# A change to a kernel

A Trainium2 kernel in raw Bass. Each change is traced through the code before it is run; then its result is given, and at the end why.

## The inputs

From the reference program:

~~~python
D_MODEL = 1024
BATCH = 1
SEQ = 256
DEPTH = 4
N_MIXERS = 3
N_A = (DEPTH + 2) // 3
N_B = (DEPTH + 1) // 3
N_C = DEPTH // 3
EPS = 1e-6
GM_CHUNK = 128
GM_GROUPS = 8
GM_INNER = 2 * D_MODEL
GM_GROUP_DIM = GM_INNER // GM_GROUPS
MLA_HEADS = 8
MLA_Q_RANK = D_MODEL // 4
MLA_KV_RANK = D_MODEL // 8
MLA_NOPE = 128
MLA_ROPE = 64
MLA_V = 128
ROPE_THETA = 10000.0
ATTN_BLOCK = 128
HG_HEADS = 8
HG_DK = 128
HG_DV = D_MODEL // HG_HEADS
HG_CHUNK = 64
FF_DIM = 2816
CONV_W = 3
DEPTH_2 = 2
D_MIX = D_MODEL
GROUP_DIM = 64
W_A = D_MIX // 4
W_SSD = D_MIX // 2
W_CONF = D_MIX - W_A - W_SSD
A_CONV = 3
SSD_HEAD_DIM = 64
SSD_HEADS = W_SSD // SSD_HEAD_DIM
SSD_GROUPS = 2
SSD_STATE = 128
SSD_CONV = 4
SSD_CHUNK = 128
SSD_XBC = W_SSD + 2 * SSD_GROUPS * SSD_STATE
CONF_KERNEL = 31
IN_COLS = 3 * W_A + W_SSD + SSD_XBC + SSD_HEADS + 2 * W_CONF
D_FF = ((8 * D_MODEL // 3 + 127) // 128) * 128
N_EXPERTS = 8
TOP_K = 2
D_FF_EXPERT = 7 * D_MODEL // 2
MOE_BLOCK = 128
EPS_2 = 1e-5
def setup_inputs(seed=0):
    out = dict(first_inputs(seed))
    for name, value in second_inputs(seed + 1).items():
        if name != "x":
            out[name + "_2"] = value
    return out
def setup_inputs(seed=0):
    import zlib
    import numpy as np
    out = dict(_drawn_inputs(seed))
    spreads = {}
    factors = {'conf_ln_g_2': 3.507,
     'conf_ln_b_2': 4.223,
     'norm_final_2': 8.125,
     'mla_q_norm_g': 3.006,
     'ssd_norm_w_2': 3.172,
     'norm_ffn_2': 2.934}
    for name, (base, spread) in spreads.items():
        noise = np.random.default_rng([zlib.crc32(name.encode()), seed]).standard_normal(out[name].shape)
        drawn = base * np.exp(spread * noise) if base else spread * noise
        out[name] = __import__('jax').numpy.asarray(drawn.astype(out[name].dtype))
    for name, factor in factors.items():
        out[name] = (out[name] * factor).astype(out[name].dtype)
    return out
~~~

## The kernel

This version passes the check below. Parts that the changes do not touch are left out, as marked.

~~~python
from contextlib import ExitStack
import concourse.bass as bass
from concourse import mybir
import numpy as np
F32 = mybir.dt.float32
I32 = mybir.dt.int32
ALU = mybir.AluOpType
ACT = mybir.ActivationFunctionType
AX_X = mybir.AxisListType.X
P = 128
TOK = 256
D = 1024
# ... lines 13 to 26 left out
EXPERTS, EF = 8, 3584
KE = EF // P
UNIT = 32
RANK_UNITS = [4, 2, 2, 3, 2, 3, 2]
TURN = [0, 6, 5, 1, 4, 2, 3, 7]
RANKS = len(RANK_UNITS)
GROUPS = [(0, 1, 2), (3, 4), (5, 6)]
BATCHES = [(0,), (1, 2), (3,), (5,), (4, 6)]
LOOP_UNITS = 2
MORE = [(0, 128), (0, 192), (1, 96), (1, 160), (1, 224), (2, 96), (2, 160), (3, 64), (4, 64), (5, 64), (6, 64)]
ENTRIES = EXPERTS + len(MORE)
UP_CHUNKS = [(4, 512), (4, 512), (4, 512), (2, 256)]
UP_SLOTS, DOWN_SLOTS = 14, 7
SLOTS = UP_SLOTS + DOWN_SLOTS
SLOT = 4096
BUFFERS = 7
# ... lines 43 to 73 left out
class ExpertCounts:
    def __init__(self):
        self.slot, self.made, self.parts, self.bank_made, self.needs, self.number = {}, {}, {}, {}, {}, {}
        slot = made = parts = 0
        bank, held, n = {}, {}, 0
# ... lines 79 to 101 left out
    for kind, i in stages:
# ... lines 103 to 120 left out
def column_layout():
    at, n = {}, 0
# ... lines 123 to 131 left out
        at[name] = n
        n += cols
    return at, n
COL, NCOL = column_layout()
CONST = {"ident": 0, "ones": P, "mean": 3 * P, "tri": 4 * P, "mask": 5 * P, "neg": 13 * P, "sel": 14 * P,
# ... lines 137 to 143 left out
        self.sem = sem
# ... lines 145 to 151 left out
    def wait(self, eng, n=1):
# ... lines 153 to 158 left out
def build(nc, ins, out, stages=STAGES):
# ... lines 160 to 164 left out
    with ExitStack() as ctx:
        def sb(name, shape, dt=F32):
            return ctx.enter_context(nc.sbuf_tensor(name, shape, dt))
        def sem(name):
            return ctx.enter_context(nc.semaphore(name))
        ring = sb("ring", [P, RING, SLAB_TILES * P])
        X = sb("X", [P, KD, TOK])
# ... lines 172 to 176 left out
        R = sb("R", [P, TOK])
        S = sb("S", [P, 2, TOK])
# ... lines 179 to 191 left out
        eps = sb("eps", [P, 2])
        small = sb("small", [P, 64])
# ... lines 194 to 196 left out
        ps = [ctx.enter_context(nc.psum_tensor(f"ps{i}", [P, 512], F32)) for i in range(8)]
# ... lines 198 to 202 left out
        mean = con[:, CONST["mean"]:CONST["mean"] + P]
# ... lines 204 to 267 left out
        moe_ready = [sem(f"moe_ready{b}") for b in range(BUFFERS)]
        moe_used = sem("moe_used")
        up_done = sem("up_done")
        gate_done = sem("gate_done")
        h_made = sem("h_made")
        h_turned = sem("h_turned")
        side_done = sem("side_done")
        side_taken = sem("side_taken")
# ... lines 276 to 281 stand in the diff
        sv_free = Count(sem("sv_free"))
        att_free = sem("att_free")
        hg_squared = Count(sem("hg_squared"))
        hg_gated = Count(sem("hg_gated"))
        y_made = Count(sem("y_made"))
        CREDIT = 4
        freed = {"act": CREDIT, "dve": CREDIT}
        def norm_of(kind, i):
            fresh = kind == "final_2" or (kind, i) == ("gmlp", 0)
            if kind == "final_2":
                return fresh, None, COL["norm_final_2"], None, None
            if kind in ("hybrid", "swiglu", "moe"):
# ... lines 294 to 298 left out
        def run(do):
            for kind, i in stages:
                if kind == "final_1":
                    do["two_norms"]()
                elif kind != "ada" and (kind, i) != ("hybrid", 0):
# ... lines 304 to 335 left out
        y_slot = [B[:, 24:28, :].rearrange("p a c -> p (a c)"), cact[:, :]]
# ... lines 337 to 339 left out
        slot_of = [ring_flat[:, 0:SLOT], ring_flat[:, SLOT:2 * SLOT],
                   B[:, 32:48, :].rearrange("p a t -> p (a t)"), B[:, 48:64, :].rearrange("p a t -> p (a t)"),
                   flat_a[:, KE * P:KE * P + SLOT], HT[:, :, :].rearrange("p a t -> p (a t)"), UW[:, 0:SLOT]]
        squared = [B[:, 4 + 2 * m:6 + 2 * m, :] if m < 2 else B[:, 24 + 2 * m:26 + 2 * m, :] for m in range(4)]
# ... lines 344 to 368 left out
        def slots_before(r, c):
            if isinstance(r, int):
                return counts.slot[r, c]
            return r * SLOTS + (UP_SLOTS if c == "down" else sum(n for n, _ in UP_CHUNKS[:c]))
        def side_before(r):
            return r * LOOP_SIDE + (counts.side - RANKS * LOOP_SIDE)
        def hidden_t(r, f, u, n=1):
            spot = (spots_of[r] if isinstance(r, int) else base_spots)[u]
            return spot[:, f * UNIT:(f + n) * UNIT]
# ... lines 378 to 384 left out
        before, total = {}, dict(freed)
# ... lines 386 to 400 left out
        def _(sp):
            sp.dma_start(cact[:, :], ins["c_rows"]).then_inc(c_ready, 16)
            sp.dma_start(X[:, :, :], ins["x"]).then_inc(in_ready, 16)
            sp.dma_start(vec[:, 0:VEC_FIRST], ins["vectors"][:, 0:VEC_FIRST]).then_inc(vec_ready, 16)
            sp.dma_start(con[:, 0:CONST_FIRST], ins["constants"][:, 0:CONST_FIRST]).then_inc(con_ready, 16)
            first_pairs = ins["w_ada"][0:ADA_FIRST].rearrange("(q k) p c -> k p q c", q=2)
            parts = 0
            for k in range(KD):
                sp.dma_start(B[:, 8 * k:8 * k + 8, :].rearrange("p (q a) t -> p q (a t)", q=2), first_pairs[k])\
                  .then_inc(ada_first[k], 16)
                lo, hi = FIRST_PARTS[parts]
                if hi == k + 1:
                    sp.dma_start(ring[:, :, lo * 256:hi * 256],
# ... lines 414 to 416 left out
            for name, use in order:
                n, tiles = SLABS[name]
                g0 = first_slab[(name, use)]
                src = ins["w_" + name]
                s = 0
                if name == "hy_in":
                    sp.wait_ge(slab_done, g0 - RING)
                    sp.dma_start(dtw[:, :], ins["w_dt"][use]).then_inc(dt_ready, 16)
                if (name, use) == ("gm_in", 1):
                    sp.dma_start(wsbs[:, :], ins["spatial"][:, 1, :]).then_inc(spatial_ready, 16)
                if g0 == 0:
                    sp.dma_start(flat_c, src[RING]).then_inc(w_ready[0], 16)
                    for b in range(1, RING):
                        sp.wait_ge(slab_done, b + 1)
                        sp.dma_start(ring[:, b, 0:tiles * P], src[RING + b]).then_inc(w_ready[b], 16)
                    sp.dma_start(wsbs[:, :], ins["spatial"][:, 0, :]).then_inc(spatial_ready, 16)
                    sp.dma_start(vec[:, VEC_FIRST:NCOL], ins["vectors"][:, VEC_FIRST:NCOL]).then_inc(vec_rest, 16)
                    s = 2 * RING
                rounds = (n - s) // RING
                if rounds > 1:
                    with sp.Fori(0, rounds) as i:
                        for b in range(RING):
                            g = g0 + s + b
                            sp.wait_ge(slab_done, i * RING + (g - RING + 1))
                            sp.dma_start(ring[:, g % RING, 0:tiles * P],
                                         src[i * RING + (use * n + s + b)]).then_inc(w_ready[g % RING], 16)
                    s += rounds * RING
                if g0 == 0:
                    sp.dma_start(con[:, CONST_FIRST:NCONST], ins["constants"][:, CONST_FIRST:NCONST]).then_inc(con_rest, 16)
                    sp.dma_start(posi[:, :], ins["positions"]).then_inc(positions_ready, 16)
                for t in range(s, n):
                    g = g0 + t
                    sp.wait_ge(slab_done, g - RING + 1)
                    sp.dma_start(ring[:, g % RING, 0:tiles * P], src[use * n + t])\
                      .then_inc(w_ready[g % RING], 16)
            def slots(r, c, e):
                at = slots_before(r, c)
                first, count = (UP_SLOTS, DOWN_SLOTS) if c == "down" else (sum(n for n, _ in UP_CHUNKS[:c]), UP_CHUNKS[c][0])
                for j in range(count):
                    n = first + j
                    b = (at + j) % BUFFERS if isinstance(r, int) else n % BUFFERS
                    if not isinstance(r, int) or at + j >= BUFFERS:
                        sp.wait_ge(moe_used, at + (j - BUFFERS + 1))
                    elif at + j == BUFFERS - 2:
                        sp.wait_ge(plan_ready, 2)
# ... lines 462 to 468 stand in the diff
                chosen = {r: sp.value_load(plan_i[0:1, TURN[r]:TURN[r] + 1], min_val=0, max_val=EXPERTS - 1) for r in group}
                for r, c in expert_order():
                    if r in group:
                        slots(r, c, chosen[r])
            sp.wait_ge(plan_ready, 2)
            end = sp.value_load(plan_i[0:1, ENTRIES:ENTRIES + 1], min_val=EXPERTS, max_val=ENTRIES)
            with sp.Fori(RANKS, end) as r:
                e = sp.value_load(plan_i[0:1, bass.ds(r, 1)], min_val=0, max_val=EXPERTS - 1)
                for c in (0, 1, 2, 3, "down"):
                    slots(r, c, e)
            h_ready.wait(sp, h_total - KD)
            for m in range(4):
                h_ready.wait(sp, 2)
                sp.dma_start(out[:, 2 * m:2 * m + 2, :], H[:, 2 * m:2 * m + 2, :]).then_inc(out_done, 16)
            sp.wait_ge(out_done, 64)
# ... lines 484 to 501 left out
        def _(pe):
# ... lines 503 to 511 left out
            def pair(bank, slot, src, n=TOK):
                for j in range(2):
                    for k in range(KD):
                        last = mm(bank[:, j * n:(j + 1) * n], ring[:, slot, k * 256 + j * P:k * 256 + j * P + P],
                                  src[:, k, :], start=(k == 0), stop=(k == KD - 1))
                return last
            def pair_as_made(bank, slot):
                for j in range(2):
                    for k in range(KD):
                        if j == 0:
                            h_ready.wait(pe)
                        last = mm(bank[:, j * TOK:(j + 1) * TOK], ring[:, slot, k * 256 + j * P:k * 256 + j * P + P],
                                  H[:, k, :], start=(k == 0), stop=(k == KD - 1))
                return last
            def first_product(sec, shifted, sums):
# ... lines 527 to 529 left out
                for j in range(2):
                    bank = ps[5 * j]
# ... lines 532 to 567 left out
            def gemm_deep(sec, src, kt, per_tile, tile_wait):
# ... lines 569 to 571 left out
                for m in range(4):
                    if m >= 2:
                        pe.wait_ge(free_dve, before[sec]["dve"] + m - 1)
                    for j in range(2):
                        bank = ps[7][:, 0:TOK] if m == 3 and j else ps[4 + m % 2][:, j * TOK:(j + 1) * TOK]
                        for part in range(per_tile):
                            g = g0 + s
                            slab_wait(g)
                            for k in range(per_slab):
# ... lines 581 to 583 left out
                                last = mm(bank, ring[:, g % RING, k * P:(k + 1) * P], src[:, kk, :],
# ... lines 585 to 587 left out
            def gemm_out(sec, src, tile_wait=None):
                g0 = first_slab[sec]
                for m in range(4):
                    slab_wait(g0 + m)
                    if tile_wait is None and m == 0:
                        banks_back(sec)
                    elif tile_wait is not None:
                        pe.wait_ge(free_act, before[sec]["act"] - 3 + m)
                    for j in range(2):
                        bank = ps[7][:, 0:TOK] if m == 3 and j else ps[m][:, j * TOK:(j + 1) * TOK]
                        for k in range(KD):
                            if tile_wait is not None and m == 0 and j == 0:
                                tile_wait(k)
                            last = mm(bank, ring[:, (g0 + m) % RING, k * 256 + j * P:k * 256 + j * P + P],
                                      src[:, k, :], start=(k == 0), stop=(k == KD - 1))
# ... lines 603 to 609 left out
            def token_sums(col, tiles, wait=lambda n: None, bank=6):
                for n, tile in enumerate(tiles):
                    wait(n)
                    for t in range(2):
                        last = mm(ps[bank][:, col + t:col + t + 1], tile[:, t * P:(t + 1) * P], mean[:, 0:1],
                                  start=n + t == 0, stop=n == len(tiles) - 1 and t == 1)
                return last
            def last_sums(m):
                for k in (2 * m, 2 * m + 1):
                    for t in range(2):
                        last = mm(ps[5][:, t:t + 1], squared[m][:, k % 2, t * P:(t + 1) * P], mean[:, 0:1],
                                  start=k + t == 0, stop=k == KD - 1 and t == 1)
                return last
            def spread_roots():
                diag_made.wait(pe)
                for t in range(2):
                    last = mm(ps[6][:, (2 + t) * P:(3 + t) * P], ones, dg[:, t, :], start=True, stop=True)
                last.then_inc(spread_done.sem, 1)
            def summed(bank=6):
                token_sums(0, [S[:, 0, :]], lambda n: sq_ready.wait(pe), bank).then_inc(stat_done.sem, 1)
            def norm(kind, i):
                _, shift, _, _, _ = norm_of(kind, i)
                if kind == "moe":
                    return
                if early(kind, i):
                    first_product(first_section(kind, i), shift is not None, summed)
# ... lines 636 to 639 left out
                elif kind == "final_2":
# ... lines 641 to 863 left out
            def hybrid(i):
# ... lines 865 to 920 left out
                def outputs():
                    diff_made.skip(pe, 1)
                    dve_pe.wait(pe)
                    for q in range(4):
                        bank, c = ps[5 + 2 * (q // 2)], (q % 2) * TOK
# ... lines 926 to 946 left out
                def conf_sums():
                    dve_pe.wait(pe)
                    token_sums(0, [A[:, 4, :], A[:, 5, :]], bank=7).then_inc(pe_act.sem, 1)
# ... lines 950 to 964 left out
                for m in range(4):
# ... lines 966 to 968 left out
                    for j in range(2):
                        bank = ps[7][:, 0:TOK] if m == 3 and j else ps[m][:, j * TOK:(j + 1) * TOK]
# ... lines 971 to 981 left out
            def moe(_):
# ... lines 983 to 989 left out
                banks_back("moe")
# ... lines 991 to 1006 left out
                def slot_ready(r, n):
                    if isinstance(r, int):
                        pe.wait_ge(moe_ready[n % BUFFERS], 16 * (n // BUFFERS + 1))
                    else:
                        pe.wait_ge(moe_ready[n % BUFFERS], r * (16 * SLOTS // BUFFERS) + 16 * (n // BUFFERS + 1))
                def bank_back(kind, which, part):
                    pe.wait_ge(side_taken, counts.needs[kind, which, part])
                def gather(r, loop=False):
                    nu = LOOP_UNITS if loop else units_of(r)
                    pe.wait_ge(put_done, r + 1)
                    for half in range((nu + 1) // 2):
                        if loop:
                            pe.wait_ge(side_taken, side_before(r - 1))
                        else:
                            bank_back("gather", r, half)
                        for u in range(2 * half, min(2 * half + 2, nu)):
                            for t in range(2):
                                for g in range(4):
                                    last = mm(ps[6 + half][g * UNIT:(g + 1) * UNIT, (u % 2) * TOK:(u % 2 + 1) * TOK],
                                              place[:, t, u * UNIT:(u + 1) * UNIT], h_tok[:, t, g * TOK:(g + 1) * TOK],
                                              start=(t == 0 and u % 2 == 0),
                                              stop=(t == 1 and (u % 2 == 1 or u == nu - 1)))
                        last.then_inc(side_done, 1)
                def flip(b, r=None):
                    if r is None:
                        pe.wait_ge(gates_put, b + 1)
                        bank_back("flip", b, 0)
                    else:
                        pe.wait_ge(gates_put, r + (len(BATCHES) - RANKS + 1))
                        pe.wait_ge(side_taken, side_before(r) + 1)
# ... lines 1037 to 1039 left out
                def scatter(b, r=None):
                    last_round = max(BATCHES[b]) if r is None else r
                    if r is None:
                        pe.wait_ge(side_taken, counts.number["flip", b, 0] + 1)
                    else:
# ... lines 1045 to 1050 stand in the diff
                            pe.wait_ge(side_taken, side_before(r) + (m + 1))
                        for j in range(2):
                            o = (2 * m + j) * P
                            last = mm(ps[7 - m % 2][:, j * TOK:(j + 1) * TOK], y_slot[flip_of[b]][:, o:o + P],
                                      gplace_t[flip_of[b]], start=True, stop=True)
                        last.then_inc(side_done, 1)
                        if r is not None and m:
                            pe.wait_ge(last_squared, r * 4 + m)
                            last_sums(m - 1)
                    if r is not None:
                        pe.wait_ge(last_squared, r * 4 + 4)
                        last_sums(3).then_inc(last_summed, 1)
                def side(step):
                    for kind, which in SIDE.get(step, []):
                        {"gather": gather, "flip": flip, "scatter": scatter}[kind](which)
                def up(r, c):
                    nu, loop = units_of(r), not isinstance(r, int)
                    hg = gathered[1] if loop else gathered[tokens_of[r]]
                    slots, width = UP_CHUNKS[c]
                    per = KD // slots
                    n = sum(k for k, _ in UP_CHUNKS[:c]) if loop else counts.slot[r, c]
                    for j in range(slots):
                        slot_ready(r, n)
                        slot = slot_of[n % BUFFERS]
                        for u in range(nu):
                            if not loop and c == 0 and j == 0 and u % 2 == 0:
                                pe.wait_ge(side_taken, counts.number["gather", r, u // 2] + 1)
                            if j == 0 and loop and c == 0 and u == 0:
                                pe.wait_ge(h_made, made_before(r, 0))
                            elif j == 0 and loop and c:
                                pe.wait_ge(h_made, made_before(r, c - 1) + (u + 1))
                            elif j == 0 and not loop and counts.bank_made[r, c][u]:
                                pe.wait_ge(h_made, counts.bank_made[r, c][u])
                            for i in range(per):
                                k = j * per + i
                                for g in range(4):
                                    last = mm(ps[u][g * UNIT:(g + 1) * UNIT, 0:width],
                                              hg[:, u * TOK + k * UNIT:u * TOK + (k + 1) * UNIT],
                                              slot[:, (4 * i + g) * width:(4 * i + g + 1) * width],
                                              start=(k == 0), stop=(k == KD - 1))
                            if u == nu - 1:
                                last.then_inc(moe_used, 1)
                            elif j == slots - 1:
                                last.then_inc(up_done, 1)
                        n += 1
                        if not loop and j == 1:
                            side((r, c))
                def down(r):
                    nu, loop = units_of(r), not isinstance(r, int)
                    n = UP_SLOTS if loop else counts.slot[r, "down"]
# ... lines 1101 to 1114 stand in the diff
                                    last = mm(ps[bank0 + u // 2][g * UNIT:(g + 1) * UNIT, (u % 2) * TOK:(u % 2 + 1) * TOK],
                                              hidden_t(r, f, u),
                                              slot[:, i * D + g * TOK:i * D + (g + 1) * TOK],
                                              start=(f == 0 and u % 2 == 0),
                                              stop=(f == KE - 1 and (u % 2 == 1 or u == nu - 1)))
                        last.then_inc(moe_used, 1)
                        n += 1
                        if not loop and q == 1:
                            side((r, "down"))
                        if loop and q == 1:
                            gather(r + 1, True)
                            flip(0, r)
                gather(0)
                for r, c in expert_order():
                    if c == "down":
                        down(r)
# ... lines 1131 to 1135 left out
                with pe.Fori(RANKS, end) as r:
                    pe.wait_ge(side_taken, side_before(r - 1) + 1)
                    for c in range(len(UP_CHUNKS)):
                        up(r, c)
                    down(r)
                    scatter(0, r)
            pe.wait_ge(con_ready, 16)
            run({"norm": norm, "two_norms": two_norms, "ada": lambda _: None, "gmlp": gmlp, "ffn": ffn, "mla": mla, "hgrn": hgrn,
                 "hybrid": hybrid, "swiglu": swiglu, "moe": moe})
        @block.scalar
        def _(act):
# ... lines 1147 to 1173 left out
            def root(dst, src, n, e=0):
                return af(dst, src, ACT.Sqrt, bias=eps[:, e:e + 1], scale=1.0 / n)
            def tiles(buf, m0=0):
                return lambda m: buf[:, bass.ds(m * 2 + m0, 2), :].rearrange("p a t -> p (a t)")
            def norm(kind, i):
                _, shift, _, _, _ = norm_of(kind, i)
                if kind == "final_2":
                    act.wait_ge(last_summed, ends[0])
                else:
                    stat_done.wait(act)
                af(small[:, 24:26], ps[5 if kind in ("moe", "final_2") else 6][:, 0:2], ACT.Sqrt, bias=eps[:, 0:1] if shift is not None else eps[:, 1:2])\
                    .then_inc(root_done.tick(), 1)
                if (kind, i) == ("gmlp", 0):
                    dve_act.wait(act)
                    for k in range(KD):
                        act.wait_ge(ada_used, 2 * k + 2)
                        af(mod[:, k:k + 1], mod[:, k:k + 1], ACT.Identity, bias=V("ada_b", k))
                        step(af(acol[:, k:k + 1], mod[:, KD + k:KD + k + 1], ACT.Identity, bias=gcol[:, k:k + 1],
                                scale=V("mix_g", k)))
                        dve_act.wait(act)
                        af(H[:, k, :], T[:, k, :], ACT.Identity, bias=mod[:, k:k + 1], scale=acol[:, k:k + 1])\
                            .then_inc(h_ready.sem, 1)
                elif shift is not None:
                    for k in range(KD):
                        dve_act.wait(act)
                        af(H[:, k, :], T[:, k, :], ACT.Identity, bias=mod[:, shift + k:shift + k + 1])\
                            .then_inc(h_ready.sem, 1)
            def two_norms():
                stat_done.skip(act, 1)
                dve_act.wait(act)
                af(small[:, 24:26], small[:, 24:26], ACT.Sqrt)
                af(small[:, 28:30], small[:, 26:28], ACT.Sqrt, bias=eps[:, 1:2]).then_inc(root_done.tick(), 1)
            def ada(_):
# ... lines 1207 to 1209 left out
                af(T[:, 4:8, :], X[:, 4:8, :], ACT.Square).then_inc(act_done.tick(), 1)
# ... lines 1211 to 1240 left out
            def ffn(i):
# ... lines 1242 to 1244 left out
                def one(m, b, i4):
# ... lines 1246 to 1250 left out
                    src = first if isinstance(m, int) and m == 0 else ps[b % 4]
                    for half in range(2):
                        c = m * 8 + (COL["ff_conv"] + i * KF * 8 + half * 4)
                        ins = af(C[:, b % 4, half, :], src[:, half * TOK:(half + 1) * TOK], ACT.Identity,
                                 bias=vec[:, bass.ds(c + 3, 1)], scale=vec[:, bass.ds(c + 2, 1)])
# ... lines 1256 to 1283 left out
            def mla(_):
# ... lines 1285 to 1290 left out
                af(B[:, 2, :], ps[1][:, 0:TOK], ACT.Square).then_inc(latent_squared.tick(), 1)
# ... lines 1292 to 1337 left out
            def hgrn(_):
# ... lines 1339 to 1358 left out
                def take(n):
# ... lines 1360 to 1364 left out
                    else:
                        L = LEVELS[n]
                        for lo in range(0, P, 2 * L):
                            for b in range(4):
                                src = ps[4 + b][lo:lo + L, :].rearrange("p (h t c) -> p h t c", t=2, c=P)
# ... lines 1370 to 1406 left out
                for b in range(4):
                    pe_done.wait(act)
                    ins = af(B[:, 16 + 2 * b:18 + 2 * b, :].rearrange("p a t -> p (a t)"), ps[4 + b][:, :], ACT.Ln,
                             bias=eps[:, 0:1], scale=1.0 / P)
# ... lines 1411 to 1415 left out
            def hybrid(i):
                sec, g0 = ("hy_in", i), first_slab[("hy_in", i)]
                d0 = before[sec]["dve"]
                def last_taps(t, k0):
                    act.wait_ge(slab_done, g0 + t + 1)
                    for j in range(2):
                        w = COL["conv_ssd"] + (i * 8 + k0 + j) * 5
                        ins = af(B[:, 4 + k0 + j, :], ps[t % 4][:, j * TOK:(j + 1) * TOK], ACT.Identity,
                                 bias=vec[:, w + 4:w + 5], scale=vec[:, w + 3:w + 4])
# ... lines 1425 to 1435 left out
                af(B[:, 20, :], B[:, 20, :], ACT.Ln, bias=ones[:, 0:1]).then_inc(act_done.tick(), 1)
# ... lines 1437 to 1455 left out
                af(small[:, 24:28], ps[4][:, 0:4], ACT.Sqrt, bias=eps[:, 1:2], scale=D / 256)\
# ... lines 1457 to 1460 left out
                af(small[:, 28:30], ps[7][:, 0:2], ACT.Sqrt, bias=eps[:, 1:2], scale=D / W_CONF)\
                    .then_inc(act_done.tick(), 1)
                dve_act.wait(act)
                for k in range(2):
                    ins = af(B[:, 62 + k, :], A[:, 2 + k, :], ACT.Silu, bias=V("conf_ln_b", i * 2 + k),
                             scale=V("conf_ln_g", i * 2 + k))
                ins.then_inc(act_pe.tick(), 1)
            def moe(_):
# ... lines 1469 to 1478 left out
                def gates(r, c):
                    nu, width = units_of(r), UP_CHUNKS[c][1]
                    for u in range(nu):
                        if u == nu - 1:
                            act.wait_ge(moe_used, slots_before(r, c) + UP_CHUNKS[c][0])
                        else:
                            act.wait_ge(up_done, parts_before(r, c) + (u + 1))
                        af(gate_buf[u][:, 0:width // 2], ps[u][:, 0:width // 2], ACT.Silu).then_inc(gate_done, 1)
                def rows(r):
# ... lines 1488 to 1496 stand in the diff
                for r, c in expert_order():
                    if c == "down":
                        rows(r)
                    else:
                        gates(r, c)
                act.wait_ge(plan_ready, 2)
                end = act.value_load(plan_i[0:1, ENTRIES:ENTRIES + 1], min_val=EXPERTS, max_val=ENTRIES)
                ends.append(end)
                with act.Fori(RANKS, end) as r:
# ... lines 1506 to 1511 stand in the diff
        @block.vector
        def _(dve):
            tt, ts, stt = nc.vector.tensor_tensor, nc.vector.tensor_scalar, nc.vector.scalar_tensor_tensor
            def step(ins):
# ... lines 1516 to 1522 left out
            def square(k, n=2):
                xs = X[:, k:k + n, :]
# ... lines 1525 to 1534 left out
            def times_gain(k, n, gain):
                for t in range(k, k + n):
                    ins = ts(X[:, t, :], X[:, t, :], vec[:, gain + t:gain + t + 1], None, ALU.mult)
                return ins
            def u_tiles(nxt, k, n):
                for t in range(k, k + n):
                    if nxt[0] == "final_1":
                        col = V("norm_mix_2", t)
                    else:
                        _, shift, gain, _, _ = norm_of(*nxt)
                        col = acol[:, t:t + 1] if shift is not None else vec[:, gain + t:gain + t + 1]
                    ins = ts(U[:, t, 0:TOK], X[:, t, :], col, None, ALU.mult)
                ins.then_inc(u_ready.tick(), 1)
            def next_columns(nxt):
                _, shift, gain, scale, _ = norm_of(*nxt)
                if shift is not None:
                    nc.vector.tensor_copy(U[:, :, TOK:TOK + 1], mod[:, shift:shift + KD].rearrange("p (k o) -> p k o", o=1))
                    step(stt(out=acol[:, :], in0=mod[:, scale:scale + KD], scalar=1.0, in1=vec[:, gain:gain + KD],
                             op0=ALU.add, op1=ALU.mult))
            def residual(sec, per_bank, gated, nxt, between=lambda m: None, gain=None):
                g0 = first_slab[sec]
                def add(m, k, n, bank):
                    if gated:
                        for j in range(n):
                            ins = stt(out=X[:, k + j, :], in0=bank[:, j * TOK:(j + 1) * TOK],
                                      scalar=gcol[:, k + j:k + j + 1], in1=X[:, k + j, :], op0=ALU.mult, op1=ALU.add)
                    else:
                        xs = X[:, k:k + n, :].rearrange("p a t -> p (a t)")
                        ins = tt(xs, xs, bank[:, 0:n * TOK], ALU.add)
                    return ins
                ahead = nxt[0] in ("final_1", "moe") or early(*nxt)
# ... lines 1566 to 1620 left out
            def norm(kind, i):
                fresh, shift, gain, scale, gate = norm_of(kind, i)
# ... lines 1623 to 1635 left out
                for k in range(KD):
# ... lines 1637 to 1639 left out
                    else:
                        col = acol[:, k:k + 1] if shift is not None else vec[:, gain + k:gain + k + 1]
# ... lines 1642 to 1674 left out
            def ada(_):
# ... lines 1676 to 1683 left out
                for k in range(KD):
# ... lines 1685 to 1694 left out
                    tt(T[:, k, :], X[:, k, :], ps[6][:, TOK:512], ALU.mult).then_inc(dve_act.tick(), 1)
# ... lines 1696 to 1776 left out
            def ffn(i):
                sec = ("ff_up", i)
                def one(m):
                    src = S[:, :, :].rearrange("p a t -> p (a t)") if m == 0 else ps[m % 4]
# ... lines 1781 to 1879 left out
            def hgrn(_):
                lb = lbs[:, 0:4, :]
                src = vec[:, COL["hg_lb"]:COL["hg_lb"] + DEPTH * KD].rearrange("p (d k) -> p d k", d=DEPTH)
                step(tt(lbs[:, 4:6, :], src[:, 0:2, :], src[:, 2:4, :], ALU.max))
                step(tt(lbs[:, 4, :], lbs[:, 4, :], lbs[:, 5, :], ALU.max))
                tt(lb, src, lbs[:, 4:5, :].to_broadcast([P, 4, KD]), ALU.subtract).then_inc(dve_act.tick(), 1)
# ... lines 1886 to 1909 left out
                def halves(ap, L):
# ... lines 1911 to 1919 left out
                def decayed(n):
# ... lines 1921 to 1923 left out
                    tt(right, right, halves(qc, LEVELS[n])[1], ALU.mult).then_inc(dve_pe.tick(), 1)
# ... lines 1925 to 2118 left out
            def moe(_):
# ... lines 2120 to 2186 left out
                def take_tokens(r, half):
# ... lines 2188 to 2191 left out
                    ins.then_inc(side_taken, 1)
# ... lines 2193 to 2231 left out
                def put_gates(b):
                    dst, at = gplace[flip_of[b]], 0
                    for r in BATCHES[b]:
                        ins = put(dst, 4, units_of(r), slice(TURN[r], TURN[r] + 1), at)
                        at += units_of(r)
                    if at < 4:
                        ins = nc.vector.memset(dst[:, :, at * UNIT:P], 0.0)
                    ins.then_inc(gates_put, 1)
                def mult(r, c):
                    nu, half, loop = units_of(r), UP_CHUNKS[c][1] // 2, not isinstance(r, int)
                    def turn(u):
                        dve.wait_ge(h_made, made_before(r, c) + (u + 1))
                        nc.vector.transpose(hidden_t(r, 8 * c, u, half // UNIT), hidden[u][:, 0:half]).then_inc(h_turned, 1)
                    for u in range(nu):
                        if loop:
                            dve.wait_ge(h_turned, made_before(r, c - 1) + (u + 1) if c else made_before(r, 0))
                        elif counts.bank_made[r, c][u]:
# ... lines 2249 to 2251 left out
                            .then_inc(h_made, 1)
                        if u:
                            turn(u - 1)
                    turn(nu - 1)
# ... lines 2256 to 2271 stand in the diff
                        if kind == "gather":
                            for half in range((units_of(which) + 1) // 2):
                                take_tokens(which, half)
                            if which < RANKS:
                                put_tokens(which + 1)
                        elif kind == "flip":
                            take_gates(which, counts.number["flip", which, 0])
                            if which in after_flip:
                                put_gates(after_flip[which])
                        else:
# ... lines 2282 to 2287 stand in the diff
                    side((r, c))
                    if c != "down":
                        mult(r, c)
                add(counts.number["scatter", LAST_BATCH, 0])
                dve.wait_ge(plan_ready, 2)
                end = dve.value_load(plan_i[0:1, ENTRIES:ENTRIES + 1], min_val=EXPERTS, max_val=ENTRIES)
                with dve.Fori(RANKS, end) as r:
                    mult(r, 0)
                    mult(r, 1)
                    nc.vector.memset(gplace[0][:, :, LOOP_UNITS * UNIT:P], 0.0)
                    put(gplace[0], 4, LOOP_UNITS, bass.ds(r, 1)).then_inc(gates_put, 1)
                    put(place, 0, LOOP_UNITS, bass.ds(r + 1, 1)).then_inc(put_done, 1)
                    mult(r, 2)
                    mult(r, 3)
                    dve.wait_ge(side_done, side_before(r) + 1)
                    for u in range(LOOP_UNITS):
# ... lines 2304 to 2310 stand in the diff
            for b in range(CREDIT):
                nc.vector.memset(small[:, 48 + b:49 + b], 0.0).then_inc(free_act, 1)
                nc.vector.memset(small[:, 56 + b:57 + b], 0.0).then_inc(free_dve, 1)
            run({"norm": norm, "two_norms": two_norms, "ada": ada, "gmlp": gmlp, "ffn": ffn, "mla": mla, "hgrn": hgrn,
                 "hybrid": hybrid, "swiglu": swiglu, "moe": moe})
# ... lines 2316 to 2327 left out
def lay_out(v):
# ... lines 2329 to 2359 left out
    a["w_dt"] = np.stack([np.concatenate([w[:, 2304:2312], zeros(D, UNIT - SSD_HEADS)], 1).reshape(KD, P, UNIT)
                          .transpose(1, 0, 2).reshape(P, KD * UNIT) for w in f["w_in_2"]])
# ... lines 2362 to 2365 left out
    for g, u in zip(f["moe_w_gate_2"][0], f["moe_w_up_2"][0]):
        w = np.stack([g, u]).reshape(2, 4, KD, UNIT, EF).transpose(0, 2, 1, 3, 4).reshape(2, KD, P, EF)
# ... lines 2368 to 2441 left out
~~~

## The check

Each version is built for the chip and then run in the instruction-level simulator with its race detector on. The run must end, and the outputs must be finite and agree with the reference within bounds. A version can fail by a data race, a semaphore race, a deadlock, NaN or inf, wrong values, a read of memory that it has not written, or a refusal by the build. The simulator fills memory that was never written with NaN and refuses most reads of bytes that still belong to an earlier tile. The race detector takes semaphore waits and drains, with what follows from them, as order. Queue order serves between TensorE's matmuls and transposes, except in the row-tile case below; on another engine it does not order a compute instruction's write after an earlier compute instruction's read, whatever the distance. It also counts as data races, when nothing orders them, two engines on one PSUM bank and 32-partition quadrant, reads included; two matmuls from different row tiles of one tiling mode into one bank and quadrant; and two Pool instructions in which different Q7 cores both read or both write the same 16 partitions, the cores being counted from each operand's start partition. A wait on an engine's compute instruction covers its earlier compute instructions. Most reads of SBUF or PSUM bytes last written under another tensor's name are refused, padding included.

## Change 1, to the kernel above

~~~diff
--- before.py
+++ after.py
@@ -276,6 +276,8 @@
         gates_put = sem("gates_put")
         put_done = sem("put_done")
         y_done = sem("y_done")
+        y_second = sem("y_second")
+        half_ready = sem("half_ready")
         last_squared = sem("last_squared")
         last_summed = sem("last_summed")
         eps_ready = sem("eps_ready")
@@ -462,7 +464,11 @@
                         sp.wait_ge(side_done, 1)
                     src = ins["w_moe_up"][e * UP_SLOTS + n] if n < UP_SLOTS else \
                         ins["w_moe_down"][e * DOWN_SLOTS + (n - UP_SLOTS)]
-                    sp.dma_start(slot_of[b], src).then_inc(moe_ready[b], 16)
+                    if not isinstance(r, int) and n == SLOTS - 1:
+                        sp.dma_start(slot_of[b][:, 0:SLOT // 2], src[:, 0:SLOT // 2]).then_inc(half_ready, 16)
+                        sp.dma_start(slot_of[b][:, SLOT // 2:SLOT], src[:, SLOT // 2:SLOT]).then_inc(moe_ready[b], 16)
+                    else:
+                        sp.dma_start(slot_of[b], src).then_inc(moe_ready[b], 16)
             sp.wait_ge(slab_done, slabs_before_moe)
             sp.wait_ge(plan_ready, 1)
             for group in GROUPS:
@@ -1045,6 +1051,8 @@
                         pe.wait_ge(side_taken, side_before(r) + 2)
                     for m in range(4):
                         pe.wait_ge(y_done, last_round * 4 + (m + 1))
+                        if r is not None:
+                            pe.wait_ge(y_second, r * 4 + (m + 1))
                         if r is None:
                             bank_back("scatter", b, m)
                         elif m >= 2:
@@ -1101,14 +1109,21 @@
                     bank0 = 4 if loop else y_bank[r]
                     if loop:
                         pe.wait_ge(y_done, r * 4)
+                        pe.wait_ge(y_second, r * 4)
                     elif y_bank_free[r]:
                         pe.wait_ge(y_done, 4 * y_bank_free[r])
                     for q in range(DOWN_SLOTS):
-                        slot_ready(r, n)
+                        halves = loop and q == DOWN_SLOTS - 1
+                        if not halves:
+                            slot_ready(r, n)
                         slot = slot_of[n % BUFFERS]
                         if q % 2 == 0:
                             pe.wait_ge(h_turned, made_before(r, q // 2) + nu)
                         for i in range(4):
+                            if halves and i == 0:
+                                pe.wait_ge(half_ready, r * 16 + (16 - 16 * RANKS))
+                            elif halves and i == 2:
+                                slot_ready(r, n)
                             f = 4 * q + i
                             for u in range(nu):
                                 for g in range(4):
@@ -1488,9 +1503,11 @@
                     nu, loop = units_of(r), not isinstance(r, int)
                     bank0, at = (4, 0) if loop else (y_bank[r], batch_at(r))
                     dst = y_slot[0 if loop else flip_of[batch_of[r]]]
+                    if loop:
+                        af(small[:, 47:48], eps[:, 0:1], ACT.Sqrt)
                     act.wait_ge(moe_used, slots_before(r, "down") + DOWN_SLOTS)
                     for g in range(4):
-                        for u in range(nu):
+                        for u in range(1 if loop else nu):
                             ins = af(dst[(at + u) * UNIT:(at + u + 1) * UNIT, g * TOK:(g + 1) * TOK],
                                      ps[bank0 + u // 2][g * UNIT:(g + 1) * UNIT, (u % 2) * TOK:(u % 2 + 1) * TOK], ACT.Copy)
                         ins.then_inc(y_done, 1)
@@ -1506,6 +1523,9 @@
                     for c in range(len(UP_CHUNKS)):
                         gates(r, c)
                     rows(r)
+                    for m in range(4):
+                        act.wait_ge(side_taken, side_before(r) + (m + 3))
+                        af(squared[m], X[:, 2 * m:2 * m + 2, :], ACT.Square).then_inc(last_squared, 1)
             act.wait_ge(eps_ready, 2)
             run({"norm": norm, "two_norms": two_norms, "ada": ada, "gmlp": gmlp, "ffn": ffn, "mla": mla, "hgrn": hgrn,
                  "hybrid": hybrid, "swiglu": swiglu, "moe": moe})
@@ -2256,16 +2276,17 @@
                 def take_gates(b, at):
                     dve.wait_ge(side_done, at + 1)
                     nc.vector.tensor_copy(gplace_t[flip_of[b]], ps[6][:, 0:TOK]).then_inc(side_taken, 1)
-                def add(at, r=None):
+                def second_rows(r):
+                    dve.wait_ge(moe_used, slots_before(r, "down") + DOWN_SLOTS)
+                    for g in range(4):
+                        nc.vector.tensor_copy(y_slot[0][UNIT:2 * UNIT, g * TOK:(g + 1) * TOK],
+                                              ps[4][g * UNIT:(g + 1) * UNIT, TOK:2 * TOK]).then_inc(y_second, 1)
+                def add(at):
                     dve.wait_ge(side_taken, at)
                     for m in range(4):
                         dve.wait_ge(side_done, at + (m + 1))
                         xs = X[:, 2 * m:2 * m + 2, :].rearrange("p a t -> p (a t)")
                         tt(xs, xs, ps[7 - m % 2][:, :], ALU.add).then_inc(side_taken, 1)
-                        if r is not None:
-                            dve.wait_ge(side_taken, at + (m + 1))
-                            tt(squared[m], X[:, 2 * m:2 * m + 2, :], X[:, 2 * m:2 * m + 2, :], ALU.mult)\
-                                .then_inc(last_squared, 1)
                 after_flip = {0: 2, 1: 4, 2: 3}
                 def side(step):
                     for kind, which in SIDE.get(step, []):
@@ -2282,6 +2303,7 @@
                             add(counts.number["scatter", which, 0])
                 nc.vector.memset(small[:, 46:47], 0.0).then_inc(last_squared, 4 * RANKS)
                 nc.vector.memset(small[:, 45:46], 0.0).then_inc(last_summed, RANKS)
+                nc.vector.memset(small[:, 44:45], 0.0).then_inc(y_second, 4 * RANKS)
                 put_gates(0)
                 put_gates(1)
                 for r, c in expert_order():
@@ -2304,7 +2326,8 @@
                         ins = nc.vector.transpose(gathered[1][:, u * TOK:(u + 1) * TOK], ps[6][:, u * TOK:(u + 1) * TOK])
                     ins.then_inc(side_taken, 1)
                     take_gates(0, side_before(r) + 1)
-                    add(side_before(r) + 2, r)
+                    second_rows(r)
+                    add(side_before(r) + 2)
                     dve.wait_ge(side_taken, side_before(r) + LOOP_SIDE)
             nc.vector.memset(eps[:, 0:1], EPS).then_inc(eps_ready, 1)
             nc.vector.memset(eps[:, 1:2], EPS_2).then_inc(eps_ready, 1)
~~~

### Trace

1. The hunks, in order.
- a: new semaphores `y_second`, `half_ready`.
- b (SP, `slots`): in the loop, slot n = 20 is loaded by two DMAs; columns 0:2048 raise `half_ready`, columns 2048:4096 raise `moe_ready[b]`.
- c (PE, `scatter`): loop form adds `pe.wait_ge(y_second, r * 4 + (m + 1))`.
- d (PE, `down`): adds `pe.wait_ge(y_second, r * 4)`; for q = 6 waits on `half_ready` at i = 0 and `slot_ready` at i = 2.
- e (ACT, `rows`): loop form adds a Sqrt into `small[:, 47:48]` and copies only u = 0 out of `ps[4]`.
- f (ACT loop): four Squares of `X` into `squared[m]`, raising `last_squared`.
- g (DVE): new `second_rows` copies the u = 1 columns of `ps[4]` into `y_slot[0]`; the squaring leaves `add`.
- h (DVE): a memset of `small[:, 44:45]` raises `y_second` by 28.
- i (DVE loop): `second_rows(r)` is called before `add`.

2. Constants. RANKS = 7, UP_SLOTS = 4+4+4+2 = 14, SLOTS = 21, BUFFERS = 7, UNIT = 32, TOK = 256. The loop runs r = 7 to `end` − 1, with `end` loaded as `min_val=EXPERTS, max_val=ENTRIES`, so 8 ≤ end ≤ 19. Trip r = 7 always runs.

3. Hunk b. n = 20 gives b = 20 % 7 = 6, the buffer `UW[:, 0:SLOT]`. Does `moe_ready[6]` keep its count? It still receives one 16 per use. `slot_ready(r, 20)` waits for r·48 + 16·3: 384 at r = 7, which is 24 uses, 21 static and 3 in this trip. Both DMAs follow `sp.wait_ge(moe_used, at + (j - BUFFERS + 1))`, with at = 147+14 = 161 and j = 6, so 161: slot 13 of the trip, the previous user of buffer 6, is released. The halves are disjoint. Plain copies from SP are legal.

4. `half_ready`. The wait is r·16 − 96: 16 at r = 7, 32 at r = 8, 192 at r = 18, one DMA per trip. Can two of these DMAs be in flight on the semaphore? The one of trip 8 waits for `moe_used` ≥ 182, which PE reaches only after slot 20 of trip 7 (168), past its `half_ready` wait. Reads `slot[:, i * D + g * TOK:...]` cover 0:2048 for i = 0, 1 and 2048:4096 for i = 2, 3, each behind its own wait. This closes.

5. `y_second` counts. Seed 28; trip r adds 4. `down(7)` waits for 28, met by the seed; `down(8)` waits for 32, all four copies of trip 7; `down(18)` for 72. `scatter` at r = 7 waits for 29..32, matching copies g = 0..3. Scatter step m reads `y_slot` columns 2m·128 to (2m+2)·128, which is g = m. The index matches.

6. Is there a cycle? DVE's `take_gates` needs `flip(0, r)`, issued inside `down` at q = 1. `second_rows` then needs `moe_used` ≥ 168, raised at the end of `down`. The scatter needs `side_taken` ≥ side_before+2, raised by `take_gates`, before `second_rows`. ACT's Squares wait for `side_taken` ≥ side_before + m + 3, raised by add m, which needs scatter m. PE waits for `last_squared` ≥ r·4 + m only after issuing scatter m, and that Square needs add m − 1. Every wait points backwards.

7. Hunk f. With the gather's take at +1 and `take_gates` at +2, add m raises `side_taken` to +3+m, so the Square reads `X` after its update. `last_squared`: seed 28, then 29..32 in trip 7, as PE expects. Is `squared[m]` overwritten in trip 8 before `last_sums` of trip 7 has read it? Square m of trip 8 follows add m, which follows `side_done` from trip 8's scatter matmul, later on PE than those sums; a wait on an engine's compute instruction covers its earlier compute instructions. Is `X` rewritten by add m of trip 8 before Square m of trip 7 read it? PE waits for `last_squared` ≥ 32 before trip 8's scatter, and the add waits on that scatter. Both close.

8. The Sqrt of hunk e. It reads `eps[:, 0:1]`, behind `act.wait_ge(eps_ready, 2)`. It writes `small[:, 47:48]`; the printed DVE memsets use 44, 45, 46 and 48 to 59. Successive trips write it again on ACT; between them ACT waits on `moe_used`, which follows PE's wait on `h_made`, whose link to `gate_done` lies in lines 2249 to 2251, left out. Nothing printed reads column 47. Users of column 44 in the left-out lines cannot be seen.

9. Who touches `ps[4]` after `down(7)`? The matmuls fill `ps[4][g*32:(g+1)*32, (u % 2)*256:...]` for u = 0, 1: one bank, four quadrants. Before the change ACT alone read both halves. Now:
- ACT: `act.wait_ge(moe_used, slots_before(r, "down") + DOWN_SLOTS)` = 168, then for g = 0..3 reads `ps[4][g*32:(g+1)*32, 0:256]`, raising `y_done`.
- DVE: `dve.wait_ge(moe_used, slots_before(r, "down") + DOWN_SLOTS)` = 168, then for g = 0..3 reads `ps[4][g*32:(g+1)*32, 256:512]`, raising `y_second`.
For g = 0 both read bank 4, partitions 0 to 31; likewise for each later g.

10. Does anything order the two? `second_rows` holds no wait on `y_done`. DVE's earlier waits in the trip (`side_done` for the gather and the flip, and those of `mult`) trace back to ACT's `gates` of trip 7 at the latest, which come before `rows`. ACT's `rows` holds no wait on `y_second`; its earlier waits on `up_done` and `moe_used` trace to DVE's `mult`, before `second_rows`. `y_done` and `y_second` join only on PE, in `scatter`, after the reads. The `moe_used` wait orders each reader after the matmuls and releases both at once.

11. Do disjoint columns or read-only access excuse it? The Trainium skill, page "PSUM — Partial Sum Buffer", states that any two engines on one bank and quadrant collide, a ScalarE read with a VectorE read included, on the same or on disjoint columns; only another quadrant or bank is clean. Both engines walk g in the same order from the same release, with no stagger. The check counts exactly this pair as a data race. The four pairs are unordered on every schedule.

12. Remaining accesses. The SBUF writes are disjoint: ACT fills partitions 0 to 31 of `y_slot[0]`, DVE 32 to 63. Refilling `ps[4]` in `down(8)` is behind `y_done` ≥ 32 and `y_second` ≥ 32. DVE's overwrite of `y_slot[0]` in trip 8 follows `moe_used` ≥ 189, after trip 7's scatter matmuls. The copy has one fp32 PSUM input, 32 partitions on both sides, starting at multiples of 32; on a copy between different start quadrants the Trainium skill does not say that it is refused. The removed `dve.wait_ge(side_taken, at + (m + 1))` guarded only the removed squaring, and step 7 shows its replacement.

13. Weighing. Counts, cycles and the split DMA close. One fault stands, certain since trip 7 always runs: ACT's Copy in `rows(7)` and DVE's `tensor_copy` in `second_rows(7)` read bank 4 in the same quadrant with no order. A refusal of the cross-quadrant copy is only possible and has no printed support. The forecast is a data race, a PSUM bank conflict on `ps[4]` in the first loop trip.

Verdict before the run: it fails with a data race (chance of passing: 4 in 100).

### Result

The version failed with a data race.

~~~text
PsumBankConflict: PSUM bank conflict (core 0): Activation READ(ps4) and the earlier DVE READ(ps4) both use PSUM bank 4, partitions 0-31, and nothing orders them: the earlier instruction is DVE instruction #2101 and engine Activation is only synchronized with DVE instructions through #2099.
Prior Instruction I-18613 : DVE TensorCopy wait:S[moe_used]>=R[DVE_tmp_18610] out=[dt.float32@B_set+530432:[[16384, 32], [1, 256]]] in=[dt.float32@ps4_set+256:[[512, 32], [1, 256]]]  update:S[y_second]++1
Current Instruction I-14810 : ACT Activation wait:S[moe_used]>=R[Activation_tmp_14807] out=[dt.float32@B_set+6144:[[16384, 32], [1, 256]]] in=[dt.float32@ps4_set:[[512, 32], [1, 256]], 0, 1, 0] func=ActivationFunctionType.Copy  update:S[y_done]++1
~~~

## Trying a fix

Steps 9 to 11 found this fault: the message's Activation I-14810 is the Copy in `rows` and DVE I-18613 is the `tensor_copy` in `second_rows`, both at g = 0 on bank 4, partitions 0-31. Each DVE read must wait for that quadrant's `y_done`.

~~~diff
--- before.py
+++ after.py
@@ -2280,4 +2280,5 @@
                     dve.wait_ge(moe_used, slots_before(r, "down") + DOWN_SLOTS)
                     for g in range(4):
+                        dve.wait_ge(y_done, r * 4 + (g + 1))
                         nc.vector.tensor_copy(y_slot[0][UNIT:2 * UNIT, g * TOK:(g + 1) * TOK],
                                               ps[4][g * UNIT:(g + 1) * UNIT, TOK:2 * TOK]).then_inc(y_second, 1)
~~~

Trip 7 waits for `y_done` 29 to 32, so each DVE read follows ACT's read of its quadrant; the two engines then meet only on different quadrants. `rows` waits on nothing from `second_rows`, so no cycle arises, and ACT's next Copy follows `down`, which waits on `y_second`. The main risk is a hidden second fault: ACT's Squares now read `X` while left-out final code on DVE may rewrite it. That seems less likely than a pass. Chance of passing: 83 in 100.

The patched version passed the check.

The run confirms that the wait removes the conflict and that the Squares pass the detector; the patched version was not run on a chip. It cures the fault, giving up overlap of the two reads within a quadrant; different quadrants can still overlap. "must wait" is too strong: the opposite order or another bank for u = 1 would also do. The forecast's doubt about left-out final code was a guess.

## Why change 1 failed

The rule comes from the check and from the Trainium skill, page "PSUM — Partial Sum Buffer": two engines must not use one bank and quadrant at once, reads and disjoint columns included. Before the change ScalarE alone read both halves of `ps[4]`. A chip would be harmed where the reads overlap: the page reports status 1004 and mostly wrong data for colliding readers.

The trace in hindsight. The trace's forecast was right; steps 9 to 11 decided it. Two statements are false. Step 8, "48 to 59": with `CREDIT = 4` the memsets use 48 to 51 and 56 to 59. Step 10, "join only on PE, in `scatter`": `down` also waits on both. Step 10's "trace to DVE's `mult`" holds for the earlier waits in `gates` but leaves out the wait of `rows` itself on `moe_used`: through `flip`'s wait on `side_before(r) + 1` it reaches the later gather transposes, still before `second_rows`. Steps 8 and 10 rested on the left-out link from `gate_done` to `h_made`; step 2 took the declared bounds of `end`. The patched version keeps the cross-quadrant copy, the Sqrt into column 47 and the memset of column 44, so its pass settles the doubts of steps 8 and 12 for the check alone.

To carry over. When the evacuation of a PSUM result is split between ScalarE and VectorE, list bank and 32-partition quadrant for each access: on disjoint columns behind a shared wait on the matmul, two engines in one bank and quadrant can still collide, and the check counts them as a race. Order the two engines' accesses to each shared quadrant, or give each engine its own bank or its own quadrants.
